# Tile stage: earlier start of the expert gathers with a small index head, faster draining of the previous tile's V picks, start-up loads split over two queues, and w_out scaling moved into tile 0

A Trainium2 kernel in raw Bass, reviewed for correctness before it was run.

## The reference

~~~python
import math
import jax, jax.numpy as jnp
from jax import lax
import numpy as np
D_MODEL = 1024
BATCH = 1
SEQ = 1024
DEPTH = 1
CHUNK = 64
CONV_W = 4
EPS = 1e-6
SSD_HEADS = 8
SSD_HEAD_DIM = 64
SSD_WIDTH = SSD_HEADS * SSD_HEAD_DIM
SSD_GROUPS = 2
SSD_STATE = 128
SSD_BC = SSD_GROUPS * SSD_STATE
SSD_CONV_CH = SSD_WIDTH + 2 * SSD_BC
GDN_HEADS = 4
GDN_HEAD_K = 128
GDN_HEAD_V = 128
GDN_KEY_WIDTH = GDN_HEADS * GDN_HEAD_K
GDN_WIDTH = GDN_HEADS * GDN_HEAD_V
GDN_CONV_CH = 2 * GDN_KEY_WIDTH + GDN_WIDTH
MIX_WIDTH = SSD_WIDTH + GDN_WIDTH
OFF_SSD_Z = 0
OFF_SSD_XBC = OFF_SSD_Z + SSD_WIDTH
OFF_SSD_DT = OFF_SSD_XBC + SSD_CONV_CH
OFF_GDN_QKV = OFF_SSD_DT + SSD_HEADS
OFF_GDN_GATE = OFF_GDN_QKV + GDN_CONV_CH
OFF_GDN_BETA = OFF_GDN_GATE + GDN_WIDTH
OFF_GDN_ALPHA = OFF_GDN_BETA + GDN_HEADS
IN_COLS = OFF_GDN_ALPHA + GDN_HEADS
PEER_HEADS = 8
PEER_DK = 256
PEER_HALF = PEER_DK // 2
N_KEYS = 128
N_EXPERTS = N_KEYS * N_KEYS
PEER_TOPK = 16
PEER_BLOCK = 128
kernel_name = 'hymba_ssd_gdn_peer_block'
def rmsnorm(x, w):
    xf = x.astype(jnp.float32)
    y = xf * lax.rsqrt(jnp.mean(xf * xf, axis=-1, keepdims=True) + EPS)
    return (y * w.astype(jnp.float32)).astype(x.dtype)
def l2norm(t):
    return t * lax.rsqrt(jnp.sum(t * t, axis=-1, keepdims=True) + EPS)
def causal_dwconv(u, w):
    c = u.shape[-1]
    return lax.conv_general_dilated(
        u, w[:, None, :].astype(u.dtype), window_strides=(1,),
        padding=[(CONV_W - 1, 0)], dimension_numbers=('NWC', 'WIO', 'NWC'),
        feature_group_count=c)
def ssd_chunked(x, dt, a, b_mat, c_mat):
    bsz, s, h, p = x.shape
    g, n = b_mat.shape[2], b_mat.shape[3]
    r = h // g
    nc = s // CHUNK
    xr = (x * dt[..., None]).reshape(bsz, nc, CHUNK, g, r, p)
    da_cum = jnp.cumsum((dt * a).reshape(bsz, nc, CHUNK, g, r), axis=2)
    br = b_mat.reshape(bsz, nc, CHUNK, g, n)
    cr = c_mat.reshape(bsz, nc, CHUNK, g, n)
    incl = jnp.tril(jnp.ones((CHUNK, CHUNK), dtype=bool))
    seg = da_cum[:, :, :, None] - da_cum[:, :, None, :]
    decay = jnp.exp(jnp.where(incl[:, :, None, None], seg, -jnp.inf))
    cb = jnp.einsum('bclgn,bcsgn->bclsg', cr, br)
    y_diag = jnp.einsum('bclsgr,bcsgrp->bclgrp', cb[..., None] * decay, xr)
    decay_to_end = jnp.exp(da_cum[:, :, -1:] - da_cum)
    states = jnp.einsum('bclgn,bclgrp->bcgrpn', br, xr * decay_to_end[..., None])
    chunk_decay = jnp.exp(da_cum[:, :, -1])
    def step(state, inp):
        dec, st = inp
        return state * dec[..., None, None] + st, state
    _, prev = lax.scan(step, jnp.zeros_like(states[:, 0]),
                       (jnp.moveaxis(chunk_decay, 1, 0), jnp.moveaxis(states, 1, 0)))
    prev = jnp.moveaxis(prev, 0, 1)
    y_off = jnp.einsum('bclgn,bcgrpn->bclgrp', cr, prev) * jnp.exp(da_cum)[..., None]
    return (y_diag + y_off).reshape(bsz, s, h, p)
def gated_delta_chunked(q, k, v, g, beta):
    b, s, h, dk = q.shape
    dv = v.shape[-1]
    nc = s // CHUNK
    def chunks(t):
        return jnp.moveaxis(t, 2, 1).reshape((b, h, nc, CHUNK) + t.shape[3:])
    q = chunks(q) * (dk ** -0.5)
    k = chunks(k)
    v = chunks(v)
    g_cum = jnp.cumsum(chunks(g), axis=-1)
    beta = chunks(beta)
    incl = jnp.tril(jnp.ones((CHUNK, CHUNK), dtype=bool))
    strict = jnp.tril(jnp.ones((CHUNK, CHUNK), dtype=bool), -1)
    decay = jnp.exp(jnp.where(incl, g_cum[..., :, None] - g_cum[..., None, :], -jnp.inf))
    kb = k * beta[..., None]
    a_mat = jnp.where(strict, jnp.einsum('bhcld,bhcsd->bhcls', kb, k) * decay, 0.0)
    eye = jnp.eye(CHUNK, dtype=jnp.float32)
    t_mat = lax.linalg.triangular_solve(a_mat + eye, jnp.broadcast_to(eye, a_mat.shape),
                                        left_side=True, lower=True, unit_diagonal=True)
    u = t_mat @ (v * beta[..., None])
    w = t_mat @ (kb * jnp.exp(g_cum)[..., None])
    qk = jnp.einsum('bhcld,bhcsd->bhcls', q, k) * decay
    q_dec = q * jnp.exp(g_cum)[..., None]
    k_dec = k * jnp.exp(g_cum[..., -1:] - g_cum)[..., None]
    chunk_decay = jnp.exp(g_cum[..., -1])
    def step(state, inp):
        u_c, w_c, qk_c, qd_c, kd_c, dec_c = inp
        v_new = u_c - w_c @ state
        o_c = qd_c @ state + qk_c @ v_new
        state = state * dec_c[..., None, None] + jnp.swapaxes(kd_c, -1, -2) @ v_new
        return state, o_c
    xs = tuple(jnp.moveaxis(t, 2, 0) for t in (u, w, qk, q_dec, k_dec, chunk_decay))
    _, o = lax.scan(step, jnp.zeros((b, h, dk, dv), jnp.float32), xs)
    o = jnp.moveaxis(o, 0, 2).reshape(b, h, s, dv)
    return jnp.moveaxis(o, 1, 2)
def hybrid_mixer(hn, w_in, ssd_conv_w, ssd_conv_b, ssd_dt_bias, ssd_a_log, ssd_d,
                 ssd_norm_w, gdn_conv_w, gdn_dt_bias, gdn_a_log, gdn_norm_w, w_out):
    f32 = jnp.float32
    b, s, _ = hn.shape
    proj = hn @ w_in
    z = proj[..., OFF_SSD_Z:OFF_SSD_XBC].astype(f32)
    xbc = jax.nn.silu(causal_dwconv(proj[..., OFF_SSD_XBC:OFF_SSD_DT], ssd_conv_w)
                      + ssd_conv_b).astype(f32)
    xs = xbc[..., :SSD_WIDTH].reshape(b, s, SSD_HEADS, SSD_HEAD_DIM)
    bm = xbc[..., SSD_WIDTH:SSD_WIDTH + SSD_BC].reshape(b, s, SSD_GROUPS, SSD_STATE)
    cm = xbc[..., SSD_WIDTH + SSD_BC:].reshape(b, s, SSD_GROUPS, SSD_STATE)
    dt = jax.nn.softplus(proj[..., OFF_SSD_DT:OFF_GDN_QKV].astype(f32) + ssd_dt_bias.astype(f32))
    a = -jnp.exp(ssd_a_log.astype(f32))
    y = ssd_chunked(xs, dt, a, bm, cm) + ssd_d.astype(f32)[:, None] * xs
    y_ssd = rmsnorm(y.reshape(b, s, SSD_WIDTH) * jax.nn.silu(z), ssd_norm_w)
    qkv = jax.nn.silu(causal_dwconv(proj[..., OFF_GDN_QKV:OFF_GDN_GATE], gdn_conv_w)).astype(f32)
    q = l2norm(qkv[..., :GDN_KEY_WIDTH].reshape(b, s, GDN_HEADS, GDN_HEAD_K))
    k = l2norm(qkv[..., GDN_KEY_WIDTH:2 * GDN_KEY_WIDTH].reshape(b, s, GDN_HEADS, GDN_HEAD_K))
    v = qkv[..., 2 * GDN_KEY_WIDTH:].reshape(b, s, GDN_HEADS, GDN_HEAD_V)
    beta = jax.nn.sigmoid(proj[..., OFF_GDN_BETA:OFF_GDN_ALPHA].astype(f32))
    g = -jnp.exp(gdn_a_log.astype(f32)) * jax.nn.softplus(
        proj[..., OFF_GDN_ALPHA:IN_COLS].astype(f32) + gdn_dt_bias.astype(f32))
    o = gated_delta_chunked(q, k, v, g, beta)
    gate = proj[..., OFF_GDN_GATE:OFF_GDN_BETA].astype(f32).reshape(b, s, GDN_HEADS, GDN_HEAD_V)
    y_gdn = (rmsnorm(o, gdn_norm_w) * jax.nn.silu(gate)).reshape(b, s, GDN_WIDTH)
    mixed = jnp.concatenate([y_ssd, y_gdn], axis=-1).astype(hn.dtype)
    return mixed @ w_out
def peer_ffn(hn, w_q, sub_keys, u_tab, v_tab):
    f32 = jnp.float32
    b, s, d = hn.shape
    t = b * s
    hf = hn.reshape(t, d)
    q = (hf @ w_q).astype(f32).reshape(t, PEER_HEADS, 2, PEER_HALF)
    scores = jnp.einsum('thpd,pkd->thpk', q, sub_keys.astype(f32))
    s1, i1 = lax.top_k(scores[:, :, 0], PEER_TOPK)
    s2, i2 = lax.top_k(scores[:, :, 1], PEER_TOPK)
    cand = (s1[..., :, None] + s2[..., None, :]).reshape(t, PEER_HEADS, PEER_TOPK * PEER_TOPK)
    top_s, top_c = lax.top_k(cand, PEER_TOPK)
    e1 = jnp.take_along_axis(i1, top_c // PEER_TOPK, axis=-1)
    e2 = jnp.take_along_axis(i2, top_c % PEER_TOPK, axis=-1)
    idx = (e1 * N_KEYS + e2).reshape(t, PEER_HEADS * PEER_TOPK)
    gates = jax.nn.softmax(top_s, axis=-1).reshape(t, PEER_HEADS * PEER_TOPK)
    nb = t // PEER_BLOCK
    def block(args):
        hb, ib, gb = args
        act = jax.nn.gelu(jnp.einsum('td,tkd->tk', hb, u_tab[ib]).astype(f32), approximate=False)
        return jnp.einsum('tk,tkd->td', (gb * act).astype(hb.dtype), v_tab[ib])
    y = lax.map(block, (hf.reshape(nb, PEER_BLOCK, d),
                        idx.reshape(nb, PEER_BLOCK, PEER_HEADS * PEER_TOPK),
                        gates.reshape(nb, PEER_BLOCK, PEER_HEADS * PEER_TOPK)))
    return y.reshape(b, s, d)
def setup_inputs(seed: int = 0) -> dict:
    key = jax.random.key(seed)
    ks = jax.random.split(key, 24)
    f32 = jnp.float32
    def nrm(k, shape, scale):
        return jax.random.normal(k, shape, f32) * scale
    def gain(k, shape):
        return 1.0 + 0.02 * jax.random.normal(k, shape, f32)
    def dt_bias(k, n):
        dt = jnp.exp(jax.random.uniform(k, (DEPTH, n), f32, math.log(1e-3), math.log(1e-1)))
        return dt + jnp.log(-jnp.expm1(-dt))
    def a_log(k, n):
        return jnp.log(jax.random.uniform(k, (DEPTH, n), f32, 1.0, 16.0))
    return {
        'x': nrm(ks[0], (BATCH, SEQ, D_MODEL), 1.0),
        'norm_mix_w': gain(ks[1], (DEPTH, D_MODEL)),
        'w_in': nrm(ks[2], (DEPTH, D_MODEL, IN_COLS), D_MODEL ** -0.5),
        'ssd_conv_w': nrm(ks[3], (DEPTH, CONV_W, SSD_CONV_CH), CONV_W ** -0.5),
        'ssd_conv_b': nrm(ks[4], (DEPTH, SSD_CONV_CH), 0.02),
        'ssd_dt_bias': dt_bias(ks[5], SSD_HEADS),
        'ssd_a_log': a_log(ks[6], SSD_HEADS),
        'ssd_d': gain(ks[7], (DEPTH, SSD_HEADS)),
        'ssd_norm_w': gain(ks[8], (DEPTH, SSD_WIDTH)),
        'gdn_conv_w': nrm(ks[9], (DEPTH, CONV_W, GDN_CONV_CH), CONV_W ** -0.5),
        'gdn_dt_bias': dt_bias(ks[10], GDN_HEADS),
        'gdn_a_log': a_log(ks[11], GDN_HEADS),
        'gdn_norm_w': gain(ks[12], (DEPTH, GDN_HEAD_V)),
        'w_out': nrm(ks[13], (DEPTH, MIX_WIDTH, D_MODEL), MIX_WIDTH ** -0.5),
        'norm_ffn_w': gain(ks[14], (DEPTH, D_MODEL)),
        'peer_w_q': nrm(ks[15], (DEPTH, D_MODEL, PEER_HEADS * PEER_DK), D_MODEL ** -0.5),
        'peer_sub_keys': nrm(ks[16], (DEPTH, 2, N_KEYS, PEER_HALF), PEER_HALF ** -0.5),
        'peer_u': nrm(ks[17], (DEPTH, N_EXPERTS, D_MODEL), D_MODEL ** -0.5),
        'peer_v': nrm(ks[18], (DEPTH, N_EXPERTS, D_MODEL), PEER_HEADS ** -0.5),
        'norm_final_w': gain(ks[19], (D_MODEL,)),
    }
def reference(x, norm_mix_w, w_in, ssd_conv_w, ssd_conv_b, ssd_dt_bias, ssd_a_log, ssd_d,
              ssd_norm_w, gdn_conv_w, gdn_dt_bias, gdn_a_log, gdn_norm_w, w_out,
              norm_ffn_w, peer_w_q, peer_sub_keys, peer_u, peer_v, norm_final_w):
    for l in range(DEPTH):
        x = x + hybrid_mixer(rmsnorm(x, norm_mix_w[l]), w_in[l], ssd_conv_w[l], ssd_conv_b[l],
                             ssd_dt_bias[l], ssd_a_log[l], ssd_d[l], ssd_norm_w[l],
                             gdn_conv_w[l], gdn_dt_bias[l], gdn_a_log[l], gdn_norm_w[l], w_out[l])
        x = x + peer_ffn(rmsnorm(x, norm_ffn_w[l]), peer_w_q[l], peer_sub_keys[l],
                         peer_u[l], peer_v[l])
    return rmsnorm(x, norm_final_w)
_drawn_inputs = setup_inputs
def setup_inputs(seed=0):
    import zlib
    import numpy as np
    out = dict(_drawn_inputs(seed))
    spreads = {}
    factors = {'ssd_d': 12.481,
     'ssd_norm_w': 8.66,
     'gdn_norm_w': 14.702,
     'norm_ffn_w': 8.287,
     'norm_final_w': 8.02}
    for name, (base, spread) in spreads.items():
        noise = np.random.default_rng([zlib.crc32(name.encode()), seed]).standard_normal(out[name].shape)
        drawn = base * np.exp(spread * noise) if base else spread * noise
        out[name] = __import__('jax').numpy.asarray(drawn.astype(out[name].dtype))
    for name, factor in factors.items():
        out[name] = (out[name] * factor).astype(out[name].dtype)
    return out
~~~

## The kernel before

This version passed the check below.

Parts that the change does not touch are left out, as marked.

~~~python
from contextlib import ExitStack
import concourse.bass as bass
from concourse import mybir
ALU = mybir.AluOpType
ACT = mybir.ActivationFunctionType
F32 = mybir.dt.float32
U32 = mybir.dt.uint32
LOG_EXP_SET = "natural_log_exp_and_others"
AX_X = mybir.AxisListType.X
P = 128
D = 1024
SEQ = 1024
KD = D // P
TILES = SEQ // P
BANK = 512
EPS = 1e-6
TAPS = 4
HALO = TAPS - 1
SSD_H, SSD_P, SSD_G = 8, 64, 2
SSD_R = SSD_H // SSD_G
SSD_W = SSD_H * SSD_P
GDN_H = 4
GDN_W = GDN_H * P
HEADS = SSD_H + GDN_H
SSD_BLOCKS = (SSD_W + 2 * SSD_G * P) // P
GDN_BLOCKS = 3 * GDN_W // P
BLOCKS = SSD_BLOCKS + GDN_BLOCKS
CONV_CH = BLOCKS * P
COL_XBC = SSD_W
COL_DT = COL_XBC + SSD_BLOCKS * P
COL_QKV = COL_DT + SSD_H
COL_GATE = COL_QKV + GDN_BLOCKS * P
COL_BETA = COL_GATE + GDN_W
COL_ALPHA = COL_BETA + GDN_H
SMALL = HEADS + GDN_H
ZG = SSD_W + GDN_W
ZGS = ZG + SMALL
ZGS_PARTS = ((0, 0, SSD_W), (SSD_W, COL_GATE, GDN_W), (ZG, COL_DT, SSD_H),
             (ZG + SSD_H, COL_ALPHA, GDN_H), (ZG + HEADS, COL_BETA, GDN_H))
TOK_B = SSD_W
TOK_Q = SSD_BLOCKS * P
TOK_K = TOK_Q + GDN_W
TOK_V = TOK_K + GDN_W
CH_FIRST = SSD_W // P
CH_N = 2 * SSD_G + GDN_H
LEVELS = [1 << n for n in range(7)]
NEG = -1e4
PEER_H = 8
TOPK = 16
LISTS = 2 * PEER_H
N_KEYS = 128
PICKS = PEER_H * TOPK
RUNS = [(a, TOPK // (a + 1)) for a in range(TOPK // 2)]
CANDS = sum(n for _, n in RUNS) + TOPK // 2
SLOTS = 10
GROUP = 32
LAG = 40
TAIL = PICKS - LAG
assert LAG % SLOTS == 0
def expert_sequence():
    seq, v = [], 0
    for n in range(PICKS):
        seq.append(("U", n, 0))
        while v < min(LAG, (n + 1) * 7 // 6 + 1):
            seq.append(("V", TAIL + v, 1))
            v += 1
        if n >= LAG:
            seq.append(("V", n - LAG, 0))
        if n % GROUP == GROUP - 1:
            seq.append(("G", n // GROUP, 0))
        if n == 3:
            seq.append(("C", PICKS // GROUP - 1, 1))
        if n % GROUP == 5 and n > GROUP:
            seq.append(("C", n // GROUP - 1, 0))
        for at, item in ((8, ("K", 0, 0)), (36, ("F", 0, 1)), (38, ("O", 0, 1)), (LAG - 1, ("X", 0, 0))):
            if n == at:
                seq.append(item)
    return seq
SEQUENCE = expert_sequence()
FIRST, FULL, LAST = "first", "full", "last"
BACKS = {FIRST: (0,), FULL: (0, 1), LAST: (1,)}
def gathers(mode):
    return [item for item in SEQUENCE if item[0] in "UV" and item[2] in BACKS[mode]]
ORDER = {mode: {item: n for n, item in enumerate(gathers(mode))} for mode in BACKS}
PACE = ([(4, .5)] * 3
# ... lines 86 to 93 left out
SEGMENTS = len(PACE) - 1
# ... lines 95 to 97 left out
SHARE_ENDS = share_ends()
# ... lines 99 to 108 left out
PE_PICKS, DVE_PICKS = split_v()
USES = [len(range(j, len(ORDER[FULL]), SLOTS)) for j in range(SLOTS)]
FEWER = LAG // SLOTS
def scope(nc):
# ... lines 113 to 117 left out
    sb = lambda name, shape, dt=F32: ctx.enter_context(nc.sbuf_tensor(name, shape, dt))
    ps = lambda name, shape, dt=F32: ctx.enter_context(nc.psum_tensor(name, shape, dt))
    def sem(name):
        taken.append(nc.alloc_semaphore(name))
        return taken[-1]
    return ctx, sb, ps, sem
def front_stage(nc, A, ch_scr, tok_scr, zgs_scr, w_out, w_q, w_late_loaded):
    ctx, sb, ps, sem = scope(nc)
    with ctx:
# ... lines 127 to 166 left out
        CONV_CONSTS = 2 * TAPS + 1
        PAIRS = TILES // 2
        LAST = BLOCKS // 2 - 1
        block = ctx.enter_context(nc.Block())
        @block.sync
        def _(sp):
# ... lines 173 to 194 left out
            with nc.allow_non_contiguous_dma(reason="the per-head columns are narrow"):
                for at, col, n in ZGS_PARTS:
                    sp.dma_start(w_zgs[:, :, at:at + n], w_in[:, :, col:col + n]).then_inc(w_zgs_loaded, 16)
            with sp.Fori(0, PAIRS) as i:
                for j in range(2):
# ... lines 200 to 202 left out
                    some = bass.ds(2 * i + j, 1)
                    sp.dma_start(w_out[:, some], w_out_src[:, some]).then_inc(w_late_loaded, 16)
                    sp.dma_start(w_q[:, some], w_q_src[:, some]).then_inc(w_late_loaded, 16)
            for s in zgs_stored:
                sp.wait_ge(s, 16 * PAIRS)
        @block.gpsimd
        def _(pool):
            with nc.allow_non_contiguous_dma(reason="one conv weight per channel"):
                for tap in range(TAPS):
                    pool.dma_start(taps[:, tap, 0:SSD_BLOCKS], A["ssd_conv_w"][0, tap].rearrange("(b p) -> p b", p=P)).then_inc(conv_consts_loaded, 16)
                    pool.dma_start(taps[:, tap, SSD_BLOCKS:], A["gdn_conv_w"][0, tap].rearrange("(b p) -> p b", p=P)).then_inc(conv_consts_loaded, 16)
                pool.dma_start(bias[:, 0:SSD_BLOCKS], A["ssd_conv_b"].rearrange("l (b p) -> p (l b)", p=P)).then_inc(conv_consts_loaded, 16)
            with pool.Fori(0, BLOCKS // 2) as i:
                for j in range(2):
                    pool.wait_ge(silu_done, 2 * i + j + 1)
                    pool.dma_start(ch_scr[bass.ds(2 * i + j, 1)].rearrange("o p t -> (o p) t"), post[:, j]).then_inc(ch_stored[j], 16)
                    pool.wait_ge(frames_done, 2 * i + j + 1)
                    pool.dma_start(tok_out[:, :, bass.ds((2 * i + j) * P, P)], frames[:, j]).then_inc(tok_stored[j], 16)
            for s in (*ch_stored, *tok_stored):
                pool.wait_ge(s, 16 * (BLOCKS // 2))
        @block.tensor
        def _(pe):
# ... lines 225 to 229 left out
            def project(i, j):
# ... lines 231 to 236 left out
                last.then_inc(proj_done, 1)
            def turn(i, j):
                pe.wait_ge(silu_done, 2 * i + j + 1)
                for t in range(TILES):
# ... lines 241 to 260 left out
            with pe.Fori(1, BLOCKS // 2) as i:
# ... lines 262 to 268 left out
                turn(i, 0)
            pe.wait_ge(w_zgs_loaded, 16 * len(ZGS_PARTS))
            pe.wait_ge(pre_done, BLOCKS)
            pe.wait_ge(frames_done, BLOCKS - 1)
# ... lines 273 to 334 left out
        def _(dve):
# ... lines 336 to 338 left out
            def scale_x(i, j):
                dve.wait_ge(rstd_done, 2 * i + j + 1)
                nc.vector.tensor_scalar(x_n[:, j, :], x_in[:, j, :], rstd[:, j:j + 1], None, ALU.mult).then_inc(xn_done, 1)
            def weigh(i, j):
                dve.wait_ge(norm_turned, 2 * i + j + 1)
                nc.vector.tensor_tensor(hn_T[:, :, bass.ds((2 * i + j) * P, P)], turned[j][:],
                                        w_col[:, :, None].broadcast_to([P, KD, P]), ALU.mult).then_inc(hnT_done, 1)
            scale_x(0, 0)
            scale_x(0, 1)
# ... lines 348 to 375 left out
            for j in range(2):
                dve.wait_ge(silu_done, 2 * (LAST - 1) + j + 1)
                conv(LAST, j)
                copy_tile(0, j)
# ... lines 380 to 396 left out
def over_heads(ap, n):
    return ap[:, None, :].broadcast_to([ap.shape[0], n, ap.shape[1]])
def view(flat, *shape):
    names = "abc"[:len(shape)]
    return flat.rearrange(f"p ({' '.join(names)}) -> p {' '.join(names)}", **dict(zip(names[1:], shape[1:])))
ARENA = 11024
def tile_stage(nc, A, ch_scr, tok_scr, zgs_scr, out, w_out, w_q, w_late_loaded):
    ctx, sb, ps, sem = scope(nc)
    NL = len(LEVELS)
    with ctx:
# ... lines 407 to 416 left out
        neg_a = sb("neg_a", [P, HEADS])
        d_head = sb("d_head", [P, SSD_H])
        eps = sb("eps_m", [P, 1])
        S_gdn = sb("S_gdn", [P, GDN_H, P])
        S_ssd = sb("S_ssd", [P, SSD_H, SSD_P])
        x2 = sb("x2", [P, D])
        picks = sb("picks", [P, PICKS], U32)
        gates = sb("gates", [P, PEER_H, TOPK])
        gates_e = sb("gates_e", [P, PICKS])
        h2_e = sb("h2_e", [P, D])
        y = sb("y", [P, D])
        at_row = sb("at_row", [P, PICKS], U32)
        at_tail = sb("at_tail", [P, LAG], U32)
        ring = sb("ring", [P, SLOTS, D])
        dots = sb("dots", [P, PICKS])
        coef = sb("coef", [P, PICKS])
        diag = sb("diag", [P, 2, P])
        stat_e = sb("stat_e", [P, 3])
        small = sb("small", [P, SMALL])
        small_abs = sb("small_abs", [P, SMALL])
        small_exp = sb("small_exp", [P, SMALL])
        soft = sb("soft", [P, HEADS])
        rate = sb("rate", [P, HEADS])
        beta_den = sb("beta_den", [P, GDN_H])
        beta_num = sb("beta_num", [P, GDN_H])
# ... lines 442 to 450 left out
        TOK = CONV_CH - SSD_G * P
# ... lines 452 to 465 left out
        G = take(SSD_H, P)
        G_flat = arena[:, place[0] - SSD_H * P:place[0]]
        k_beta, k_out, kT, kbT, A_T, qk = (take(GDN_H, P) for _ in range(6))
        Y = decay[:, SSD_H:]
# ... lines 470 to 473 left out
        M_T = view(decay_flat[:, 0:2 * GDN_W], 2, GDN_H, P)
# ... lines 475 to 490 left out
        HALF_H = PEER_H // 2
        assert place[0] <= ARENA
        place[0] = 0
        chosen = take(HALF_H, TOPK, CANDS)
        bank = ps("tile_psum", [P, 6, BANK])
        y_ps = ps("y_psum", [P, 2, BANK])
        def heads(b, n=GDN_H, w=P, at=0):
            return bank[:, b, at:at + n * w].rearrange("p (h w) -> p h w", h=n)
        square = lambda b, n=1: bank[:, b:b + n].rearrange("p b (k w) -> p (b k) w", w=P)
        s = {n: sem(n) for n in (
            "consts", "neg_a_exp", "eps_set_m", "setup_done", "keys_turned", "keys_copied",
            "mix_loaded", "x2_in", "small_in", "small_abs_done", "small_exp_done",
            "soft_log", "rate_ready", "beta_parts", "beta_ready", "soft_sum", "cums_ready", "logs_ready", "logs_copied", "exps_ready",
            "decay_log", "decay_ready", "qk_sq_ready", "qk_sum", "qk_logged", "qk_r_ready", "k_hat_ready", "k_beta_ready",
            "k_in_ready", "k_turned", "kT_copied", "pairs_ready", "A_ready", "qk_ready",
            "M_ready", "Y_ready", "X_turned", "X_ready", "MX_ready", "MX_copied", "steps_ready",
            "w_ready", "w_copied", "v_new_ready", "v_new_copied", "gdn_out", "o_part", "S_gdn_part", "S_gdn_ready",
            "o_sq_ready", "o_sum", "o_logged", "o_r_ready", "o_scaled", "mix_gdn",
            "G_ready", "x_dt_ready", "x_end_ready", "ssd_out", "y_part", "y_gated", "S_ssd_part", "S_ssd_ready",
            "y_mean", "y_logged", "y_r_ready", "mix_ssd", "mix_turned", "mixT_copied", "out_proj", "x2_ready",
            "x2_mean", "x2_logged", "x2_r_ready", "ffn_row_ready", "h2_ready",
            "h_turned", "hT_copied", "q_ready", "q_copied", "q_turned", "qT_copied", "score_ready", "score_copied",
            "best_hi", "best_hi_at", "rest_ready", "best_lo", "best_lo_at",
            "key_ready", "cand_ready", "id_ready", "top_hi", "top_hi_at", "cand_rest_ready", "top_lo", "top_lo_at",
            "top_rank_ready", "chosen_ready", "chosen_id", "top_id_ready", "picks_ready", "shifted_ready", "weight_ready",
            "total_ready", "total_inv", "gates_ready", "gates_copied", "held", "held_dve", "h2_copied",
            "at_ready", "tail_ready", "x2_copied", "gelu_ready", "coef_ready", "diag_ready", "y_ready", "res_mean", "res_logged", "res_r_ready",
            "final_row_ready", "out_ready", "out_stored")}
        filled = [sem(f"slot_filled{j}") for j in range(SLOTS)]
        used = [sem(f"slot_used{j}") for j in range(SLOTS)]
        rows = lambda t, i: t.rearrange("(i p) c -> i p c", p=P)[bass.ds(i, 1)].rearrange("o p c -> (o p) c")
        x_rows = A["x"].rearrange("b s d -> (b s) d")
        out_rows = out.rearrange("b s d -> (b s) d")
        ch_cols = ch_scr[CH_FIRST:CH_FIRST + CH_N].rearrange("b p t -> p b t")
        tables = {"U": A["peer_u"].rearrange("l e d -> (l e) d"), "V": A["peer_v"].rearrange("l e d -> (l e) d")}
        xs = tok[:, 0:SSD_W].rearrange("p (h w) -> p h w", h=SSD_H)
        B_T, C_T, q_ch = ch[:, 0:SSD_G], ch[:, SSD_G:2 * SSD_G], ch[:, 2 * SSD_G:]
        e_in, e_all, e_out = exps[:, 0], exps[:, 1], exps[:, 2]
        N_CONST = 16
        LOADS = 4
        def mode_of(e):
            return FULL if not isinstance(e, int) or 0 < e < TILES else LAST if e else FIRST
        def uses_before(j, e):
            return USES[j] * e - FEWER if mode_of(e) != FIRST else 0
        def slot_of(item, e):
# ... lines 536 to 538 left out
        def after_use(eng, item, e):
            if item in ORDER[mode_of(e)]:
                j, turn = slot_of(item, e), turn_of(item, e)
            else:
# ... lines 543 to 546 left out
                turn = uses_before(j, e) - USES[j] + n // SLOTS + 1
            eng.wait_ge(used[j], turn + 1)
        def after_fill(eng, item, e):
            eng.wait_ge(filled[slot_of(item, e)], 16 * turn_of(item, e))
        def expert_share(e, do):
            done = [0, 0]
# ... lines 553 to 562 left out
        def tile_loop(eng, body):
            body(0, None)
            body(1, 0)
            with eng.Fori(2, TILES) as i:
                body(i, i - 1)
            body(None, TILES - 1)
            body(None, TILES)
        block = ctx.enter_context(nc.Block())
        @block.sync
        def _(sp):
            head_row = lambda name, n: A[name][0:1, 0:n].broadcast_to([P, n])
            with nc.allow_non_contiguous_dma(reason="norm weights by channel"):
                for dst, src in ((ident[:], A["c_ident"]), (upper[:], A["c_upper"]), (ones[:], A["c_ones"]),
                                 (floor[:], A["c_floor"]), (level[:], A["c_level"]), (rank[:], A["c_rank"]),
                                 (w_rows[0:KD], A["norm_ffn_w"].rearrange("l (k p) -> (l k) p", p=P)),
                                 (w_rows[KD:], A["norm_final_w"].rearrange("(k p) -> k p", p=P)),
                                 (w_mix[:, 0:4], A["ssd_norm_w"].rearrange("l (k p) -> p (l k)", p=P)),
                                 (w_mix[:, 4:5], A["gdn_norm_w"].rearrange("l p -> p l")),
                                 (head_bias[:, 0:SSD_H], head_row("ssd_dt_bias", SSD_H)),
                                 (head_bias[:, SSD_H:HEADS], head_row("gdn_dt_bias", GDN_H)),
                                 (neg_a[:, 0:SSD_H], head_row("ssd_a_log", SSD_H)),
                                 (neg_a[:, SSD_H:], head_row("gdn_a_log", GDN_H)),
                                 (d_head[:], head_row("ssd_d", SSD_H)),
                                 (view(ring[:, 0, 0:2 * P], 2, P), A["peer_sub_keys"].rearrange("l two k d -> k (l two) d"))):
                    sp.dma_start(dst, src).then_inc(s["consts"], 16)
            def body(m, e):
                if m is not None:
                    if e is not None:
                        sp.wait_ge(s["picks_ready"], m)
                        sp.wait_ge(s["gates_ready"], m)
                    sp.dma_start(tok[:, 0:TOK_B + SSD_G * P], rows(tok_scr, m)[:, 0:TOK_B + SSD_G * P]).then_inc(s["mix_loaded"], 16)
                    sp.dma_start(tok[:, TOK_B + SSD_G * P:], rows(tok_scr, m)[:, TOK_Q:]).then_inc(s["mix_loaded"], 16)
                    sp.dma_start(ch, ch_cols[:, :, bass.ds(m * P, P)]).then_inc(s["mix_loaded"], 16)
                    sp.dma_start(zgs, rows(zgs_scr, m)).then_inc(s["mix_loaded"], 16)
                    if e is not None:
                        sp.wait_ge(s["x2_copied"], e + 1)
                    sp.dma_start(x2[:], rows(x_rows, m)).then_inc(s["x2_in"], 16)
            tile_loop(sp, body)
        @block.gpsimd
        def _(pool):
            def body(m, e):
                if e is None:
                    return
                mode = mode_of(e)
                if mode != FIRST:
                    nc.gpsimd.tensor_copy(at_tail[:], at_row[:, TAIL:]).then_inc(s["tail_ready"], 1)
                    pool.wait_ge(s["tail_ready"], e)
                if mode != LAST:
                    pool.wait_ge(s["picks_ready"], e + 1)
                    pool.sem_inc(s["held"])
                    nc.gpsimd.tensor_copy(at_row[:], picks[:]).then_inc(s["at_ready"], 1)
                    pool.wait_ge(s["at_ready"], e + 1)
                for item in gathers(mode):
                    kind, n, back = item
                    j = slot_of(item, e)
                    at = at_tail[:, n - TAIL:n - TAIL + 1] if back else at_row[:, n:n + 1]
                    pool.wait_ge(used[j], turn_of(item, e))
                    pool.sem_inc(s["held"])
                    pool.indirect_dma_start(ring[:, j], None, tables[kind],
                                            bass.IndirectOffsetOnAxis(ap=at, axis=0)).then_inc(filled[j], 16)
                for j in range(SLOTS):
                    turns = len(range(j, len(gathers(mode)), SLOTS))
                    pool.wait_ge(filled[j], 16 * (uses_before(j, e) + turns))
            tile_loop(pool, body)
        @block.tensor
        def _(pe):
            def do(item, e):
                kind, n, back = item
                if kind == "F":
                    pe.wait_ge(s["res_mean"], e)
                    row_of(1, (y_ps[:, 0], y_ps[:, 1])).then_inc(s["final_row_ready"], 1)
                if kind != "V" or n not in PE_PICKS:
                    return
                k = PE_PICKS.index(n)
                if k == 0 and mode_of(e) != FIRST:
                    pe.wait_ge(s["out_ready"], e - back)
                pe.wait_ge(s["diag_ready"], len(PE_PICKS) * (e - back) + k + 1)
                after_fill(pe, item, e)
                for half in range(2):
# ... lines 642 to 651 left out
            def steps(m, share):
# ... lines 653 to 734 left out
                    share()
                pe.wait_ge(s["mix_ssd"], m + 1)
                pe.wait_ge(s["mix_gdn"], m + 1)
                pe.wait_ge(s["S_ssd_ready"], m + 1)
                for k in range(KD):
                    last = nc.tensor.transpose(heads(k // 4)[:, k % 4], mix[:, k * P:(k + 1) * P], ident[:])
                last.then_inc(s["mix_turned"], 1)
                share()
                pe.wait_ge(s["mixT_copied"], m + 1)
                for half in range(D // BANK):
                    for k in range(KD):
                        last = nc.tensor.matmul(bank[:, 2 + half], mixT[:, k], w_out[:, k, half * BANK:(half + 1) * BANK],
                                                start=(k == 0), stop=(k == KD - 1))
                        if k % 4 == 3:
                            if half and k == KD - 1:
                                last.then_inc(s["out_proj"], 1)
                            share()
                row_of(0, (bank[:, 0], bank[:, 1])).then_inc(s["ffn_row_ready"], 1)
                share()
# ... lines 754 to 769 left out
                for b in range(4):
# ... lines 771 to 783 left out
                    share()
            pe.wait_ge(s["consts"], 16 * N_CONST)
            pe.wait_ge(w_late_loaded, 16 * 2 * KD)
            for half in range(2):
                last = nc.tensor.transpose(bank[:, 0, half * P:(half + 1) * P], ring[:, 0, half * P:(half + 1) * P], ident[:])
            last.then_inc(s["keys_turned"], 1)
            pe.wait_ge(s["keys_copied"], 1)
            def body(m, e):
                share = expert_share(e, do)
# ... lines 793 to 797 left out
        def _(act):
            def do(item, e):
                kind, n, back = item
                if kind == "G":
                    after_use(act, ("U", (n + 1) * GROUP - 1, 0), e)
                    group = slice(n * GROUP, (n + 1) * GROUP)
                    nc.scalar.activation(coef[:, group], dots[:, group], ACT.Gelu).then_inc(s["gelu_ready"], 1)
                    nc.scalar.preload_act_table_set(LOG_EXP_SET)
                if kind == "V" and n in PE_PICKS:
                    k = PE_PICKS.index(n)
                    act.wait_ge(s["coef_ready"], PICKS // GROUP * (e - back) + n // GROUP + 1)
                    if k >= 2:
                        after_use(act, ("V", PE_PICKS[k - 2], back), e)
                    nc.scalar.activation(diag[:, k % 2], ident[:], ACT.Copy, scale=coef[:, n:n + 1]).then_inc(s["diag_ready"], 1)
                if kind == "F":
                    act.wait_ge(s["y_ready"], e)
                    nc.scalar.activation(y_ps[:].rearrange("p b w -> p (b w)"), y[:], ACT.Square, scale=D ** -0.5,
                                         accum_out=stat_e[:, 0:1]).then_inc(s["res_mean"], 1)
                    act.wait_ge(s["res_mean"], e)
                    nc.scalar.activation(stat_e[:, 1:2], stat_e[:, 0:1], ACT.Ln, bias=eps[:]).then_inc(s["res_logged"], 1)
                    act.wait_ge(s["res_logged"], e)
                    nc.scalar.activation(stat_e[:, 2:3], stat_e[:, 1:2], ACT.Exp, scale=-0.5).then_inc(s["res_r_ready"], 1)
                if kind == "O":
                    act.wait_ge(s["out_ready"], e)
                    act.dma_start(rows(out_rows, e - 1), y[:]).then_inc(s["out_stored"], 16)
            def steps(m, share):
# ... lines 824 to 827 left out
                act.wait_ge(s["small_exp_done"], m + 1)
                nc.scalar.activation(soft[:], small_exp[:, 0:HEADS], ACT.Ln, bias=1.0).then_inc(s["soft_log"], 1)
                nc.scalar.activation(qk_sq, tok[:, SSD_W + SSD_G * P:TOK - GDN_W], ACT.Square).then_inc(s["qk_sq_ready"], 1)
                share()
# ... lines 832 to 867 left out
                act.wait_ge(s["o_part"], 3 * (m + 1))
                nc.scalar.activation(view(qk_sq[:, 0:GDN_W], GDN_H, P), o_gdn, ACT.Square, scale=P ** -0.5).then_inc(s["o_sq_ready"], 1)
                share()
                act.wait_ge(s["o_sum"], m + 1)
# ... lines 872 to 900 left out
                    if b < 3:
                        share()
                act.wait_ge(s["score_ready"], 4 * (m + 1))
                nc.scalar.copy(score, square(0, 4)).then_inc(s["score_copied"], 1)
                share()
                for _ in range(16):
                    share()
                act.wait_ge(s["shifted_ready"], m + 1)
                nc.scalar.activation(weight, shifted, ACT.Exp).then_inc(s["weight_ready"], 1)
            nc.scalar.preload_act_table_set(LOG_EXP_SET)
            act.wait_ge(s["consts"], 16 * N_CONST)
            act.wait_ge(s["eps_set_m"], 1)
            nc.scalar.activation(neg_a[:], neg_a[:], ACT.Exp).then_inc(s["neg_a_exp"], 1)
            act.wait_ge(s["keys_turned"], 1)
            nc.scalar.copy(keys_T[:], bank[:, 0, 0:2 * P].rearrange("p (n k) -> p n k", n=2)).then_inc(s["keys_copied"], 1)
            def body(m, e):
                share = expert_share(e, do)
                if m is not None:
                    steps(m, share)
                share(last=True)
# ... lines 921 to 923 left out
        def _(dve):
            tt, ts, stt = nc.vector.tensor_tensor, nc.vector.tensor_scalar, nc.vector.scalar_tensor_tensor
            def do(item, e):
# ... lines 927 to 937 left out
                if kind == "C":
                    group = slice(n * GROUP, (n + 1) * GROUP)
                    dve.wait_ge(s["gates_copied"], e - back + 1)
                    dve.wait_ge(s["gelu_ready"], PICKS // GROUP * (e - back) + n + 1)
                    tt(coef[:, group], coef[:, group], gates_e[:, group], ALU.mult).then_inc(s["coef_ready"], 1)
                if kind == "X":
                    dve.wait_ge(s["out_stored"], 16 * e + 1)
                    nc.vector.tensor_copy(y[:], x2[:]).then_inc(s["x2_copied"], 1)
                if kind == "V" and n in DVE_PICKS:
                    k = DVE_PICKS.index(n)
                    dve.wait_ge(s["coef_ready"], PICKS // GROUP * (e - back) + n // GROUP + 1)
                    if k == 0:
                        dve.wait_ge(s["x2_copied"], e - back + 1)
                    else:
                        after_use(dve, ("V", DVE_PICKS[k - 1], back), e)
# ... lines 953 to 956 left out
                if kind == "F":
                    after_use(dve, ("V", PE_PICKS[-1], 1), e)
                    after_use(dve, ("V", DVE_PICKS[-1], 1), e)
                    tt(y[:], y[:], y_ps[:].rearrange("p b w -> p (b w)"), ALU.add).then_inc(s["y_ready"], 1)
                if kind == "O":
                    dve.wait_ge(s["res_r_ready"], e)
                    dve.wait_ge(s["final_row_ready"], e)
                    stt(out=y[:], in0=y[:], scalar=stat_e[:, 2:3], in1=y_ps[:].rearrange("p b w -> p (b w)"),
                        op0=ALU.mult, op1=ALU.mult).then_inc(s["out_ready"], 1)
            def top16(m, n, src, low, value, where, hi, hi_at, low_ready, lo, lo_at, share):
                def lists(op, last_sem):
                    for t in range(n):
# ... lines 969 to 986 left out
            def steps(m, share):
                dve.wait_ge(s["mix_loaded"], 16 * LOADS * (m + 1))
                tt(small[:], zgs[:, ZG:], head_bias[:], ALU.add).then_inc(s["small_in"], 1)
                share()
                dve.wait_ge(s["soft_log"], m + 1)
                stt(out=soft[:], in0=small[:, 0:HEADS], scalar=0.0, in1=soft[:], op0=ALU.max, op1=ALU.add).then_inc(s["soft_sum"], 1)
                dve.wait_ge(s["soft_sum"], m + 1)
                tt(rate[:], soft[:], neg_a[:], ALU.mult).then_inc(s["rate_ready"], 1)
                b_exp = small_exp[:, HEADS:]
                ts(beta_den[:], b_exp, 1.0, None, ALU.add).then_inc(s["beta_parts"], 1)
                stt(out=beta_num[:], in0=small[:, HEADS:], scalar=0.0, in1=b_exp, op0=ALU.is_ge, op1=ALU.max).then_inc(s["beta_parts"], 1)
                dve.wait_ge(s["beta_parts"], 3 * m + 2)
                nc.vector.reciprocal(beta_den[:], beta_den[:]).then_inc(s["beta_parts"], 1)
                dve.wait_ge(s["beta_parts"], 3 * (m + 1))
                tt(beta[:], beta_num[:], beta_den[:], ALU.mult).then_inc(s["beta_ready"], 1)
                dve.wait_ge(s["qk_sq_ready"], m + 1)
                nc.vector.tensor_reduce(qk_ms[:], view(qk_sq, 2 * GDN_H, P), AX_X, ALU.add).then_inc(s["qk_sum"], 1)
                share()
                dve.wait_ge(s["cums_ready"], m + 1)
                nc.vector.tensor_copy(logs[:, 0:2], heads(0, 2, HEADS)).then_inc(s["logs_copied"], 1)
                dve.wait_ge(s["logs_copied"], m + 1)
                tt(logs[:, 2], logs[:, 1], logs[:, 0], ALU.subtract).then_inc(s["logs_ready"], 2)
# ... lines 1009 to 1047 left out
                share()
                for n in range(1, NL):
                    if n > 1:
                        dve.wait_ge(s["steps_ready"], (NL - 1) * m + n - 1)
                        tt(X, X, heads(2), ALU.subtract).then_inc(s["X_ready"], 1)
                        tt(Y, Y, heads(3), ALU.subtract).then_inc(s["Y_ready"], 1)
                    if n + 1 < NL:
                        dve.wait_ge(s["Y_ready"], NL * m + n)
                        tt(M_T[:, (n + 1) % 2], A_T, over_heads(level[:, n + 1], GDN_H), ALU.mult).then_inc(s["M_ready"], 1)
                    share()
                dve.wait_ge(s["steps_ready"], (NL - 1) * (m + 1))
                tt(Y, Y, heads(3), ALU.subtract).then_inc(s["Y_ready"], 1)
                dve.wait_ge(s["ssd_out"], m + 1)
                tt(y_ssd, heads(5, SSD_H, SSD_P), over_free(e_in[:, 0:SSD_H], SSD_P), ALU.mult).then_inc(s["y_part"], 1)
                tt(y_skip, xs, over_free(d_head[:], SSD_P), ALU.mult)
                dve.wait_ge(s["y_part"], 2 * m + 1)
                tt(y_ssd, y_ssd, heads(4, SSD_H, SSD_P), ALU.add).then_inc(s["y_part"], 1)
                dve.wait_ge(s["y_part"], 2 * (m + 1))
                tt(y_ssd, y_ssd, y_skip, ALU.add).then_inc(s["S_ssd_part"], 1)
                share()
                dve.wait_ge(s["S_ssd_part"], 2 * m + 1)
                tt(y_ssd, y_ssd, view(zgs[:, 0:SSD_W], SSD_H, SSD_P), ALU.mult).then_inc(s["y_gated"], 1)
                tt(S_ssd[:], S_ssd[:], over_free(e_all[:, 0:SSD_H], SSD_P), ALU.mult).then_inc(s["S_ssd_part"], 1)
                dve.wait_ge(s["S_ssd_part"], 2 * (m + 1))
# ... lines 1072 to 1085 left out
                dve.wait_ge(s["y_r_ready"], m + 1)
                ts(mix[:, 0:SSD_W], y_ssd.rearrange("p h w -> p (h w)"), stat[:, 2:3], None, ALU.mult).then_inc(s["mix_ssd"], 1)
                dve.wait_ge(s["o_sq_ready"], m + 1)
                nc.vector.tensor_reduce(r_gdn[:, 0], view(qk_sq[:, 0:GDN_W], GDN_H, P), AX_X, ALU.add).then_inc(s["o_sum"], 1)
                share()
                dve.wait_ge(s["o_r_ready"], m + 1)
                tt(o_gdn, o_gdn, over_free(r_gdn[:, 2], P), ALU.mult).then_inc(s["o_scaled"], 1)
                dve.wait_ge(s["o_scaled"], m + 1)
                tt(view(mix[:, SSD_W:], GDN_H, P), o_gdn, view(zgs[:, SSD_W:ZG], GDN_H, P), ALU.mult).then_inc(s["mix_gdn"], 1)
                share()
                for _ in range(5):
# ... lines 1097 to 1119 left out
                stt(out=cand_id[:, :, at:], in0=k[:, :, 0, n8:], scalar=float(N_KEYS),
                    in1=k[:, :, 1, 0:1].broadcast_to([P, PEER_H, n8]), op0=ALU.mult, op1=ALU.add).then_inc(s["id_ready"], 1)
                tt(cand[:, :, at:], b[:, :, 0, n8:], b[:, :, 1, 0:1].broadcast_to([P, PEER_H, n8]),
                   ALU.add).then_inc(s["cand_ready"], 1)
# ... lines 1124 to 1127 left out
                nc.vector.tensor_copy(top_rank, top_at).then_inc(s["top_rank_ready"], 1)
                tt(shifted, top, top[:, :, 0:1].broadcast_to([P, PEER_H, TOPK]), ALU.subtract).then_inc(s["shifted_ready"], 1)
                dve.wait_ge(s["top_rank_ready"], m + 1)
                full = [P, HALF_H, TOPK, CANDS]
                for half in range(2):
# ... lines 1133 to 1138 left out
                    dve.wait_ge(s["chosen_ready"], 2 * m + half + 1)
                    tt(chosen, chosen, cand_id[:, hs, None, :].broadcast_to(full), ALU.mult).then_inc(s["chosen_id"], 1)
                    share()
                    dve.wait_ge(s["chosen_id"], 2 * m + half + 1)
# ... lines 1143 to 1148 left out
                dve.wait_ge(s["total_inv"], m + 1)
                tt(gates[:], weight, over_free(total[:], TOPK), ALU.mult).then_inc(s["gates_ready"], 1)
                dve.wait_ge(s["top_id_ready"], 2 * (m + 1))
                nc.vector.tensor_copy(picks[:].rearrange("p (h k) -> p h k", h=PEER_H), top_id).then_inc(s["picks_ready"], 1)
            nc.vector.memset(eps[:], EPS).then_inc(s["eps_set_m"], 1)
            nc.vector.memset(S_gdn[:], 0.0).then_inc(s["setup_done"], 1)
            nc.vector.memset(S_ssd[:], 0.0).then_inc(s["setup_done"], 1)
            dve.wait_ge(s["consts"], 16 * N_CONST)
            nc.vector.memset(head_bias[:, HEADS:], 0.0).then_inc(s["setup_done"], 1)
            dve.wait_ge(w_late_loaded, 16 * 2 * KD)
            for k in range(KD):
                nc.vector.tensor_scalar(w_out[:, k], w_out[:, k], w_mix[:, min(k, 4):min(k, 4) + 1], None,
                                        ALU.mult).then_inc(s["setup_done"], 1)
            dve.wait_ge(s["neg_a_exp"], 1)
            ts(neg_a[:], neg_a[:], -1.0, None, ALU.mult).then_inc(s["setup_done"], 1)
            dve.wait_ge(s["setup_done"], 4 + KD)
            for j in range(SLOTS):
                dve.sem_inc(used[j])
            dve.sem_inc(s["out_stored"])
            def body(m, e):
                share = expert_share(e, do)
                if m is not None:
                    steps(m, share)
                share(last=True)
                if m is not None:
                    dve.wait_ge(s["h2_ready"], m + 1)
                    if e is not None:
                        after_use(dve, ("U", PICKS - 1, 0), e)
                    dve.wait_ge(s["ffn_row_ready"], 2 * (m + 1))
# ... lines 1178 to 1180 left out
def program(nc, A, out):
    ch_scr = nc.dram_tensor("ch_scr", [BLOCKS, P, SEQ], F32).ap()
    tok_scr = nc.dram_tensor("tok_scr", [SEQ, CONV_CH], F32).ap()
    zgs_scr = nc.dram_tensor("zgs_scr", [SEQ, ZGS], F32).ap()
    with (nc.sbuf_tensor("w_out", [P, KD, D], F32) as w_out, nc.sbuf_tensor("w_q", [P, KD, LISTS * P], F32) as w_q,
          nc.semaphore("w_late_loaded") as w_late_loaded):
        front_stage(nc, A, ch_scr, tok_scr, zgs_scr, w_out, w_q, w_late_loaded)
        tile_stage(nc, A, ch_scr, tok_scr, zgs_scr, out, w_out, w_q, w_late_loaded)
_OUT = ((1, SEQ, D), "float32")
# ... lines 1190 to 1201 left out
def kernel(**inputs):
# ... lines 1203 to 1208 left out
    for name, value in {**inputs, **constants()}.items():
        a = _np.ascontiguousarray(value)
        arrays[f"in_{name}_dram"] = a
        args[name] = nc.dram_tensor(f"in_{name}_dram", a.shape, _mybir.dt.from_np(a.dtype), kind="ExternalInput").ap()
    out = nc.dram_tensor("out_0_dram", _OUT[0], _mybir.dt.from_np(_np.dtype(_OUT[1])), kind="ExternalOutput").ap()
# ... lines 1214 to 1217 left out
~~~

## The change

The change shortens the start of the tile stage and the seam between expert rounds. The constants are loaded from two DMA queues, and the in-place scaling of `w_out` runs among the first tile's triangular-inverse steps instead of before it. The gather engine no longer drains every slot at the end of a round. It starts the next round from a ten-entry copy of the picks (`at_head`) and refreshes `at_row` once all ten slots have turned over. The previous tile's tail V picks are spread 4 per 3 U picks, so the final norm and the store come earlier.

~~~diff
--- before.py
+++ after.py
@@ -55,14 +55,15 @@
 SLOTS = 10
 GROUP = 32
 LAG = 40
 TAIL = PICKS - LAG
+HEAD = SLOTS
 assert LAG % SLOTS == 0
 def expert_sequence():
     seq, v = [], 0
     for n in range(PICKS):
         seq.append(("U", n, 0))
-        while v < min(LAG, (n + 1) * 7 // 6 + 1):
+        while v < min(LAG, (n + 1) * 4 // 3 + 1):
             seq.append(("V", TAIL + v, 1))
             v += 1
         if n >= LAG:
             seq.append(("V", n - LAG, 0))
@@ -71,9 +72,9 @@
         if n == 3:
             seq.append(("C", PICKS // GROUP - 1, 1))
         if n % GROUP == 5 and n > GROUP:
             seq.append(("C", n // GROUP - 1, 0))
-        for at, item in ((8, ("K", 0, 0)), (36, ("F", 0, 1)), (38, ("O", 0, 1)), (LAG - 1, ("X", 0, 0))):
+        for at, item in ((8, ("K", 0, 0)), (30, ("F", 0, 1)), (33, ("O", 0, 1)), (LAG - 1, ("X", 0, 0))):
             if n == at:
                 seq.append(item)
     return seq
 SEQUENCE = expert_sequence()
@@ -426,8 +427,9 @@
         h2_e = sb("h2_e", [P, D])
         y = sb("y", [P, D])
         at_row = sb("at_row", [P, PICKS], U32)
         at_tail = sb("at_tail", [P, LAG], U32)
+        at_head = sb("at_head", [P, HEAD], U32)
         ring = sb("ring", [P, SLOTS, D])
         dots = sb("dots", [P, PICKS])
         coef = sb("coef", [P, PICKS])
         diag = sb("diag", [P, 2, P])
@@ -497,9 +499,9 @@
         def heads(b, n=GDN_H, w=P, at=0):
             return bank[:, b, at:at + n * w].rearrange("p (h w) -> p h w", h=n)
         square = lambda b, n=1: bank[:, b:b + n].rearrange("p b (k w) -> p (b k) w", w=P)
         s = {n: sem(n) for n in (
-            "consts", "neg_a_exp", "eps_set_m", "setup_done", "keys_turned", "keys_copied",
+            "consts", "neg_a_exp", "eps_set_m", "setup_done", "w_out_ready", "keys_turned", "keys_copied",
             "mix_loaded", "x2_in", "small_in", "small_abs_done", "small_exp_done",
             "soft_log", "rate_ready", "beta_parts", "beta_ready", "soft_sum", "cums_ready", "logs_ready", "logs_copied", "exps_ready",
             "decay_log", "decay_ready", "qk_sq_ready", "qk_sum", "qk_logged", "qk_r_ready", "k_hat_ready", "k_beta_ready",
             "k_in_ready", "k_turned", "kT_copied", "pairs_ready", "A_ready", "qk_ready",
@@ -513,9 +515,9 @@
             "best_hi", "best_hi_at", "rest_ready", "best_lo", "best_lo_at",
             "key_ready", "cand_ready", "id_ready", "top_hi", "top_hi_at", "cand_rest_ready", "top_lo", "top_lo_at",
             "top_rank_ready", "chosen_ready", "chosen_id", "top_id_ready", "picks_ready", "shifted_ready", "weight_ready",
             "total_ready", "total_inv", "gates_ready", "gates_copied", "held", "held_dve", "h2_copied",
-            "at_ready", "tail_ready", "x2_copied", "gelu_ready", "coef_ready", "diag_ready", "y_ready", "res_mean", "res_logged", "res_r_ready",
+            "at_ready", "head_ready", "tail_ready", "x2_copied", "gelu_ready", "coef_ready", "diag_ready", "y_ready", "res_mean", "res_logged", "res_r_ready",
             "final_row_ready", "out_ready", "out_stored")}
         filled = [sem(f"slot_filled{j}") for j in range(SLOTS)]
         used = [sem(f"slot_used{j}") for j in range(SLOTS)]
         rows = lambda t, i: t.rearrange("(i p) c -> i p c", p=P)[bass.ds(i, 1)].rearrange("o p c -> (o p) c")
@@ -569,22 +571,13 @@
             body(None, TILES)
         block = ctx.enter_context(nc.Block())
         @block.sync
         def _(sp):
-            head_row = lambda name, n: A[name][0:1, 0:n].broadcast_to([P, n])
             with nc.allow_non_contiguous_dma(reason="norm weights by channel"):
                 for dst, src in ((ident[:], A["c_ident"]), (upper[:], A["c_upper"]), (ones[:], A["c_ones"]),
                                  (floor[:], A["c_floor"]), (level[:], A["c_level"]), (rank[:], A["c_rank"]),
-                                 (w_rows[0:KD], A["norm_ffn_w"].rearrange("l (k p) -> (l k) p", p=P)),
-                                 (w_rows[KD:], A["norm_final_w"].rearrange("(k p) -> k p", p=P)),
                                  (w_mix[:, 0:4], A["ssd_norm_w"].rearrange("l (k p) -> p (l k)", p=P)),
-                                 (w_mix[:, 4:5], A["gdn_norm_w"].rearrange("l p -> p l")),
-                                 (head_bias[:, 0:SSD_H], head_row("ssd_dt_bias", SSD_H)),
-                                 (head_bias[:, SSD_H:HEADS], head_row("gdn_dt_bias", GDN_H)),
-                                 (neg_a[:, 0:SSD_H], head_row("ssd_a_log", SSD_H)),
-                                 (neg_a[:, SSD_H:], head_row("gdn_a_log", GDN_H)),
-                                 (d_head[:], head_row("ssd_d", SSD_H)),
-                                 (view(ring[:, 0, 0:2 * P], 2, P), A["peer_sub_keys"].rearrange("l two k d -> k (l two) d"))):
+                                 (w_mix[:, 4:5], A["gdn_norm_w"].rearrange("l p -> p l"))):
                     sp.dma_start(dst, src).then_inc(s["consts"], 16)
             def body(m, e):
                 if m is not None:
                     if e is not None:
@@ -609,21 +602,25 @@
                     pool.wait_ge(s["tail_ready"], e)
                 if mode != LAST:
                     pool.wait_ge(s["picks_ready"], e + 1)
                     pool.sem_inc(s["held"])
-                    nc.gpsimd.tensor_copy(at_row[:], picks[:]).then_inc(s["at_ready"], 1)
-                    pool.wait_ge(s["at_ready"], e + 1)
-                for item in gathers(mode):
+                    nc.gpsimd.tensor_copy(at_head[:], picks[:, 0:HEAD]).then_inc(s["head_ready"], 1)
+                    pool.wait_ge(s["head_ready"], e + 1)
+                for turn, item in enumerate(gathers(mode)):
                     kind, n, back = item
                     j = slot_of(item, e)
-                    at = at_tail[:, n - TAIL:n - TAIL + 1] if back else at_row[:, n:n + 1]
+                    if turn == SLOTS and mode != LAST:
+                        nc.gpsimd.tensor_copy(at_row[:], picks[:]).then_inc(s["at_ready"], 1)
+                        pool.wait_ge(s["at_ready"], e + 1)
+                    if back:
+                        at = at_tail[:, n - TAIL:n - TAIL + 1]
+                    else:
+                        assert turn >= SLOTS or n < HEAD
+                        at = (at_row if turn >= SLOTS else at_head)[:, n:n + 1]
                     pool.wait_ge(used[j], turn_of(item, e))
                     pool.sem_inc(s["held"])
                     pool.indirect_dma_start(ring[:, j], None, tables[kind],
                                             bass.IndirectOffsetOnAxis(ap=at, axis=0)).then_inc(filled[j], 16)
-                for j in range(SLOTS):
-                    turns = len(range(j, len(gathers(mode)), SLOTS))
-                    pool.wait_ge(filled[j], 16 * (uses_before(j, e) + turns))
             tile_loop(pool, body)
         @block.tensor
         def _(pe):
             def do(item, e):
@@ -740,8 +737,9 @@
                     last = nc.tensor.transpose(heads(k // 4)[:, k % 4], mix[:, k * P:(k + 1) * P], ident[:])
                 last.then_inc(s["mix_turned"], 1)
                 share()
                 pe.wait_ge(s["mixT_copied"], m + 1)
+                pe.wait_ge(s["w_out_ready"], KD)
                 for half in range(D // BANK):
                     for k in range(KD):
                         last = nc.tensor.matmul(bank[:, 2 + half], mixT[:, k], w_out[:, k, half * BANK:(half + 1) * BANK],
                                                 start=(k == 0), stop=(k == KD - 1))
@@ -906,8 +904,18 @@
                 for _ in range(16):
                     share()
                 act.wait_ge(s["shifted_ready"], m + 1)
                 nc.scalar.activation(weight, shifted, ACT.Exp).then_inc(s["weight_ready"], 1)
+            head_row = lambda name, n: A[name][0:1, 0:n].broadcast_to([P, n])
+            for dst, src in ((neg_a[:, 0:SSD_H], head_row("ssd_a_log", SSD_H)),
+                             (neg_a[:, SSD_H:], head_row("gdn_a_log", GDN_H)),
+                             (head_bias[:, 0:SSD_H], head_row("ssd_dt_bias", SSD_H)),
+                             (head_bias[:, SSD_H:HEADS], head_row("gdn_dt_bias", GDN_H)),
+                             (d_head[:], head_row("ssd_d", SSD_H)),
+                             (view(ring[:, 0, 0:2 * P], 2, P), A["peer_sub_keys"].rearrange("l two k d -> k (l two) d")),
+                             (w_rows[0:KD], A["norm_ffn_w"].rearrange("l (k p) -> (l k) p", p=P)),
+                             (w_rows[KD:], A["norm_final_w"].rearrange("(k p) -> k p", p=P))):
+                act.dma_start(dst, src).then_inc(s["consts"], 16)
             nc.scalar.preload_act_table_set(LOG_EXP_SET)
             act.wait_ge(s["consts"], 16 * N_CONST)
             act.wait_ge(s["eps_set_m"], 1)
             nc.scalar.activation(neg_a[:], neg_a[:], ACT.Exp).then_inc(s["neg_a_exp"], 1)
@@ -1053,8 +1061,13 @@
                         tt(Y, Y, heads(3), ALU.subtract).then_inc(s["Y_ready"], 1)
                     if n + 1 < NL:
                         dve.wait_ge(s["Y_ready"], NL * m + n)
                         tt(M_T[:, (n + 1) % 2], A_T, over_heads(level[:, n + 1], GDN_H), ALU.mult).then_inc(s["M_ready"], 1)
+                    if isinstance(m, int) and m == 0 and n < 5:
+                        dve.wait_ge(w_late_loaded, 16 * 2 * KD)
+                        for k in (2 * n - 2, 2 * n - 1):
+                            nc.vector.tensor_scalar(w_out[:, k], w_out[:, k], w_mix[:, min(k, 4):min(k, 4) + 1], None,
+                                                    ALU.mult).then_inc(s["w_out_ready"], 1)
                     share()
                 dve.wait_ge(s["steps_ready"], (NL - 1) * (m + 1))
                 tt(Y, Y, heads(3), ALU.subtract).then_inc(s["Y_ready"], 1)
                 dve.wait_ge(s["ssd_out"], m + 1)
@@ -1154,15 +1167,11 @@
             nc.vector.memset(S_gdn[:], 0.0).then_inc(s["setup_done"], 1)
             nc.vector.memset(S_ssd[:], 0.0).then_inc(s["setup_done"], 1)
             dve.wait_ge(s["consts"], 16 * N_CONST)
             nc.vector.memset(head_bias[:, HEADS:], 0.0).then_inc(s["setup_done"], 1)
-            dve.wait_ge(w_late_loaded, 16 * 2 * KD)
-            for k in range(KD):
-                nc.vector.tensor_scalar(w_out[:, k], w_out[:, k], w_mix[:, min(k, 4):min(k, 4) + 1], None,
-                                        ALU.mult).then_inc(s["setup_done"], 1)
             dve.wait_ge(s["neg_a_exp"], 1)
             ts(neg_a[:], neg_a[:], -1.0, None, ALU.mult).then_inc(s["setup_done"], 1)
-            dve.wait_ge(s["setup_done"], 4 + KD)
+            dve.wait_ge(s["setup_done"], 4)
             for j in range(SLOTS):
                 dve.sem_inc(used[j])
             dve.sem_inc(s["out_stored"])
             def body(m, e):
~~~

## The check

The check is the build for the chip, then a run in the instruction-level simulator with its race detector on. The run must end, and the outputs must be finite and agree with the reference within bounds. The ways it can end:

A. it passes
B. a data race: two accesses to the same memory (SBUF, PSUM or DRAM) that nothing orders, a PSUM bank conflict among them
C. a semaphore race: a wait that different increments can meet, or an increment or clear that is not ordered with a wait and can change what the wait sees
D. deadlock or hang: instructions wait on each other for ever, whether the build finds the cycle, the simulator stops, or the run times out
E. NaN or inf turns up in an output or on the way
F. wrong values: finite, but they differ from the reference by more than the check allows
G. a read of memory that was never written or still holds another tile's data, or an access out of bounds
H. the build refuses the kernel: no space, an operand or instruction that the hardware rules do not allow, or a check of the builder such as low-precision accumulation
I. the chip stops the program with an error

## The review, before the run

**Index buffers without the end-of-round drain (highest risk).** The removed `filled[j]` waits protected `at_row` and `at_tail` from being rewritten under gathers in flight.
- `at_row` is now written at `turn == SLOTS`. `USES` and `ORDER` imply slot = position % 10, so the ten gathers already issued cover all ten slots. Each waited `used[j] >= turn_of(item, e)`.
- For e=1 and slot 0 the previous round had 22 uses. With the initial `sem_inc` that makes 23, and turn_of is 26-4+0+1 = 23. Every old gather has therefore been consumed, and its consumer waited for `filled`.
- `at_tail` is rewritten at the start of a round. Its readers are at positions up to 69 of 256, and a later gather in the same slot waited for each one's use.
- `at_head` has the same cover: its readers are positions 0 to 9, and positions 10 to 19 wait for their use.
- The tail copy reads `at_row` before the overwrite, with `tail_ready` waited between.

**Index coverage.** In FIRST mode the first ten gathers are U0..U9, all below HEAD. In FULL they are U0 V88 V89 U1 V90 U2 V91 V92 U3 V93, so only U0..U3 read `at_head`. LAST reads `at_tail` only and skips the copy.

**`picks`.** It is now read until turn 10, and DVE rewrites it at the end of `steps`. Gathers from turn 10 on are issued after `at_ready`. DVE consumes such U rows in its shares before it writes `picks` again, so the order is transitive.

**Sequence.** With `(n + 1) * 4 // 3 + 1`, v reaches 39 at n=28 and 40 at n=29, so F at 30 follows all back Vs.
- V96, the first pick of group 3, comes at n=5, after `("C", 3, 1)` at n=3.
- F at 30 and O at 33 precede C0 (37), X (39) and the first forward V (40). `y`, `y_ps` and the two `diag` buffers therefore keep their order through `out_ready`, `out_stored` and C0 following F on DVE.
- G0 (31) now falls between F and O on ACT. ACT's F needs only earlier items, so there is no cycle. The LOG_EXP set is already active.
- X keeps its sequence index, so the `x2_copied` to `x2_in` chain is not moved past its consumer.
- Gather counts stay 216, 256 and 40, so `USES` and `FEWER` hold. The previous-round formula in `after_use` still works, since all 40 back items precede any item it looks up.

**Constants.** Eight DMAs on SP plus eight on ACT make 16 = N_CONST. Every visible waiter asks for the full 256, so arrival order does not matter. The keys in `ring[:, 0]` are read by PE before `picks_ready` can reach 1, hence before any gather.

**w_out.** n=1..4 with k = 2n-2 and 2n-1 covers 0..7 once, and only for the integer m=0. DVE waits `w_late_loaded` 256 = 16 DMAs × 16 first. PE waits `w_out_ready` KD before the projection, and that holds for later tiles too. No wait in that chain depends on the PE projection.

**setup_done.** Two state memsets, the `head_bias` memset and the `neg_a` negation make 4, which matches the new wait.

**End of kernel.** Every U and V gather has a DVE or PE consumer that waits for its `filled`, so none is left unordered at the block's end.

**Build limits.** `at_head` adds 40 bytes per partition. `w_out`, `w_q`, the arena and the ring already take about 179 KiB, and a rough total is near 207 KiB against about 208 usable, so space is tight. Two more semaphores bring this stage to about 147, under the 256 on the core, of which some are reserved.

The ACT loads are outside `allow_non_contiguous_dma`. Their last dimensions are unit-stride (4, 8 or 128 elements), and the truly strided `w_mix` loads stayed inside it. A rule against narrow runs would refuse the 16-byte ones.

**Numerics.** The same products are formed. At most the PE/DVE split of the V sum changes.

Least trust: the ACT-queue constant loads and SBUF space, both matters for the builder; after those, the `at_row` rewrite at turn 10.

Chances: A 80%, B 6%, C 1%, D 3%, E 0.5%, F 1.5%, G 1%, H 6.5%, I 0.5%.

Forecast: A.

## The result

The version passed the check.

## Which parts matter

Each of these was run through the same check:

- the change without its part at lines 623 to 744 (from `for j in range(SLOTS):`) of the kernel before: passed the check
- the change without its part at lines 910 to 1164 (from `nc.scalar.preload_act_table_set(LOG_EXP_SET)`) of the kernel before: deadlocked ("DeadlockException: Deadlock detected! / simulate(): machine quiescent with 15 timeline(s) still parked — deadlock: /   core 0 I-1048: parked on SemWait { wait: SyncWait { sync_type: semaphore, id: 203, ant_name: Some("picks_ready"), wait_mode: sem_ge_imm, wait_value: Some(1), wait_reg: None }, receive_overhead_ns: 0 }")

## Why

**Index tiles after the drain is gone.** The old round ended with `pool.wait_ge(filled[j], 16 * (uses_before(j, e) + turns))`, so no gather was in flight when `at_row` and `at_tail` were rewritten. Now the order comes from the slots.

- `at_row` is rewritten at `turn == SLOTS`. By then ten gathers have gone out, one per slot, each behind `pool.wait_ge(used[j], turn_of(item, e))`.
- Slot 0 in round e=1: the first round has 216 gathers and used the slot 22 times. The start-up `dve.sem_inc(used[j])` makes 23, and `uses_before` gives 26 - 4 = 22, so the first turn is 23. As far as the printed code shows, a consumer raises `used` after its fill wait, so every old reader of `at_row` has finished.
- `at_head` is read at positions 0 to 9 and covered by the waits at 10 to 19. `at_tail` is read up to position 69 and covered by those at 70 to 79 of the same round.
- The new copies are followed by waits on `head_ready` and `at_ready` before any gather reads them.

A refresh one turn earlier would leave slot 9's last gather of the old round without its own `used` wait before the rewrite (not run). A `HEAD` below ten would trip `assert turn >= SLOTS or n < HEAD`, because the first round starts with U0 to U9 (not run).

**Constants on two queues.** `N_CONST = 16` is now met by eight DMAs from SP and eight from ACT, and the visible waits ask for the full 256. The second run shows that the two halves belong together. With the part from line 910 left out, SP still issues only eight, so `consts` stops at 128.

In code order, DVE reaches `dve.wait_ge(s["consts"], 16 * N_CONST)` in its setup, before `steps`, and stays there. The increment of `picks_ready` stands at the end of `steps`, so it never comes. SP's second body and Pool's first working body both wait for `picks_ready` to reach 1. The message shows such a wait but does not say which of the two it is. PE and ACT stop at `consts` too. Behind that a second stop was waiting: that run keeps `pe.wait_ge(s["w_out_ready"], KD)` but has no increment for it.

**Scaling of w_out.** `n < 5` gives n = 1 to 4, and `2 * n - 2`, `2 * n - 1` cover k = 0 to 7 once. The guard on `m` limits this to the one static trip with m = 0. Eight increments meet KD = 8. Stopping at `n < 4` would give six and leave PE waiting (not run).

The first run leaves out both the removal of the drain and this PE wait, and it passed. So the check did not need the wait. The visible reason is that PE already passes `pe.wait_ge(s["mix_ssd"], m + 1)`, which DVE raises after the scaling in its own program.

**Sequence.** The faster rate places the last back V at n = 29, so `F` at 30 still follows them all. `O` at 33 comes before `C` at 37 and `X` at 39.

**Not settled.** No run has the drain removed and everything else as before. The passing version shows that the check does not need the drain in the changed kernel; about the drain, the first run shows only that keeping it also passes. The bodies of `slot_of` and `turn_of`, and the consumers' increments of `used`, are left out, so the slot count rests on the printed helpers around them. Nothing shows whether the new order is faster.

## On a chip

The page on VectorE says its drain is no data-visibility fence between its instructions, though its measured stale reads were between neighbouring instructions. In the first run the w_out hand-over rests on DVE's order up to the later `mix_ssd` increment; the full change makes PE wait for an increment from every scaling. The page on the DMA engines says an intermediate count tells nothing of which data landed; the visible waits on `consts` ask for the full 256. No chip run is shown.

## The review in hindsight

The forecast was right. The deciding step was the count for slot 0 in round e=1, 22 uses plus the start-up increment against a turn of 23, together with the remark that the ten gathers before `turn == SLOTS` cover all ten slots. That replaced the removed drain with a concrete order.

The count of eight plus eight constant loads was also the right thing to check: the run without the ACT half deadlocked.

Two smaller points. The review took `w_out_ready` as the order between DVE's scaling and PE's projection. The run without that wait passed, and the waits on `mix_ssd` and `mix_gdn` a few lines earlier could have been named as a second cover. It also gave its least trust to SBUF space and narrow loads on the ACT queue; the build accepted both.

## What to carry to other kernels

When a drain at the end of a round is removed, list every buffer it protected and find, for each, the per-slot waits before its next rewrite that cover every reader; count them with real numbers for the first round too, which may have fewer uses. When loads are split over two queues that share one semaphore, add up the increments of both against the full total, because losing one half stops every waiter for the full total, and the wait in the message may be far from the cause. When setup work moves into the loop, check that it runs exactly once and that its increments equal the new wait.
